# A change to a kernel

A Trainium2 kernel in Tile. Each change is traced through the code before it is run; then its result is given, and at the end why.

## The inputs

From the reference program:

~~~python
D_MODEL = 1024
BATCH = 1
SEQ = 512
DEPTH = 2
GRID_W = 64
CTX_LEN = 256
SSD_HEADS = 16
SSD_HEAD_DIM = 64
SSD_INNER = SSD_HEADS * SSD_HEAD_DIM
SSD_GROUPS = 2
SSD_STATE = 128
SSD_CONV = 5
SSD_CHUNK = 128
SSD_XBC = SSD_INNER + 2 * SSD_GROUPS * SSD_STATE
HG_HEADS = 8
HG_DK = 128
HG_DV = D_MODEL // HG_HEADS
HG_INNER_K = HG_HEADS * HG_DK
HG_INNER_V = HG_HEADS * HG_DV
HG_CHUNK = 64
IN_SIZES = (SSD_INNER, SSD_XBC, 2 * SSD_HEADS, HG_INNER_K, 2 * HG_INNER_K, HG_INNER_V, HG_INNER_V)
IN_TOTAL = sum(IN_SIZES)
MIX_OUT = SSD_INNER + HG_INNER_V
CONF_KERNEL = 31
D_FF = 2816
FFN_CONV = 3
N_EVEN = (DEPTH + 1) // 2
N_ODD = DEPTH // 2
ALPHA = (2 * DEPTH) ** 0.25
BETA = (8 * DEPTH) ** -0.25
EPS = 1e-5
F32 = jnp.float32
kernel_name = 'hybrid_ssd_hgrn2_conformer_dit_trunk'
_first_inputs = setup_inputs
_narrow_inputs = setup_inputs
~~~

The reference program's inputs, by name, type and shape:

~~~text
x: float32 [1, 512, 1024]
c: float32 [1, 1024]
ctx: float32 [1, 256, 1024]
c_ctx: float32 [1024]
ada_w: float32 [2, 1024, 6144]
ada_b: float32 [2, 6144]
post_ln_g: float32 [2, 2, 1024]
post_ln_b: float32 [2, 2, 1024]
mix_w_in: float32 [1, 1024, 7712]
ssd_conv_w: float32 [1, 5, 1536]
ssd_conv_b: float32 [1, 1536]
ssd_dt_bias: float32 [1, 2, 16]
ssd_a_log: float32 [1, 2, 16]
ssd_d: float32 [1, 16]
ssd_norm_w: float32 [1, 1024]
hg_lb_raw: float32 [1, 1024]
hg_norm_w: float32 [1, 1024]
mix_w_out: float32 [1, 2048, 1024]
conf_w1: float32 [1, 1024, 2048]
conf_b1: float32 [1, 2048]
conf_dw_w: float32 [1, 31, 1024]
conf_dw_b: float32 [1, 1024]
conf_ln_g: float32 [1, 1024]
conf_ln_b: float32 [1, 1024]
conf_w2: float32 [1, 1024, 1024]
conf_b2: float32 [1, 1024]
ffn_w_up: float32 [2, 1024, 5632]
ffn_conv_w: float32 [2, 3, 3, 2816]
ffn_conv_b: float32 [2, 2816]
ffn_w_down: float32 [2, 2816, 1024]
~~~

## The kernel

This version passes the check below. Parts that the changes do not touch are left out, as marked.

~~~python
from contextlib import ExitStack, nullcontext
import numpy as np
import concourse.bass as bass
import concourse.tile as tile
from concourse import mybir
F32 = mybir.dt.float32
F32R = mybir.dt.float32r
BF16 = mybir.dt.bfloat16
I32 = mybir.dt.int32
AF = mybir.ActivationFunctionType
ALU = mybir.AluOpType
AX = mybir.AxisListType
PSUM = bass.MemoryType.PSUM
P = 128
D = 1024
KT = D // P
T = 512
TC = 256
NCH = T // P
NCC = TC // P
H = 16
HD = 64
GH = 8
DFF = 2816
FT = DFF // P
DEPTH = 2
GW = 64
GR = T // GW
ALPHA = (2 * DEPTH) ** 0.25
EPS = 1e-5
KC = 31
C_Z = 0
C_XS = 1024
C_B = 2048
C_C = 2304
C_DT = 2560
C_Q = 2592
C_F = 3616
C_V = 5664
C_G = 6688
GRP = 3
HALVES = ((0, T // 2), (T // 2, T))
def weight_blocks():
    order = []
    def fm(w, col, kt=KT):
        order.extend((w, k * P, col) for k in range(kt))
    def tm(w, col, n, kt=KT):
        order.extend((w, k * P, col + j * P) for k in range(kt) for j in range(n))
    for k in range(KT):
        order.extend(("win", k * P, c) for c in (C_C, C_C + P, C_B, C_B + P, C_Q, C_Q + P))
    for i in range(3):
        tm("win", C_Z + i * 2 * P, 2)
    for i in range(2):
        fm("win", C_B + i * P)
    for g in range(2):
        for i in range(4):
            fm("win", C_XS + (g * 4 + i) * P)
        if g == 0:
            for i in range(3, 4):
                tm("win", C_Z + i * 2 * P, 2)
    for hp in range(4):
        tm("win", C_V + hp * 2 * P, 2)
        for h in (2 * hp, 2 * hp + 1):
            if h >= 2:
                fm("win", C_Q + h * P)
            fm("win", C_F + h * P)
            fm("win", C_F + (8 + h) * P)
    for half in range(2):
        tm("win", C_G + half * 512, 4)
    order.extend(("wout", k * P, i * P) for k in range(16) for i in range(5))
    for i in range(5, KT):
        fm("wout", i * P, 16)
    def pairs(w, second, n):
        cols = [c for i in range(n) for c in (second + i * P, i * P)]
        order.extend((w, k * P, c) for k in range(KT) for c in cols[:GRP])
        for c in cols[GRP:]:
            fm(w, c)
    def ffn(layer):
        pairs(f"up{layer}", DFF, FT)
        for i in range(KT):
            fm(f"dn{layer}", i * P, FT)
    ffn(0)
    pairs("cw1", D, KT)
    order.extend(("cw2", k * P, i * P) for k in range(KT) for i in range(5))
    for i in range(5, KT):
        fm("cw2", i * P)
    ffn(1)
    return order
ORDER = weight_blocks()
WB = 8
NWT = (len(ORDER) + WB - 1) // WB
PCOL = {}
def _cols():
    n = 0
    for name, cnt in (
        ("adab", DEPTH * 6 * 8), ("plg", 32), ("plb", 32), ("xcw", 60), ("xcb", 12), ("snw", 8), ("hnw", 8),
        ("cb1", 16), ("cdw", KC * 8), ("cdb", 8), ("clg", 8), ("clb", 8), ("cb2", 8),
        ("fcw", DEPTH * 9 * FT), ("fcb", DEPTH * FT),
    ):
        PCOL[name] = n
        n += cnt
    return n
NPC = _cols()
R_C, R_CC, R_DTB, R_AL, R_D = 0, 1024, 2048, 2080, 2112
NROW = 2128
def ap(t, off, dims):
    a = t[:]
    return bass.AP(tensor=a.tensor, offset=a.offset + off, ap=[list(a.ap[0])] + [list(d) for d in dims])
class Stop(Exception):
    pass
class Net:
    def __init__(self, tc, A, O, dbg=None, upto=None):
        self.tc, self.nc, self.A, self.O = tc, tc.nc, A, O
        self.dbg, self.upto = dbg or {}, upto
        self.es = ExitStack()
        self.stacks = []
        self.wpos = 0
        self.wtiles = []
        self.after = None
    def stack(self):
        s = ExitStack()
        self.stacks.append(s)
        return s
    def pool(self, name, bufs=1, space=None, side=None):
        kw = {"space": space} if space is not None else {}
        if side:
            kw["side"] = side
        return self.tc.tile_pool(name=name, bufs=bufs, reuse_waits="tile", **kw)
    def dump(self, name, t):
        if name in self.dbg:
            self.nc.sync.dma_start(out=self.dbg[name], in_=t)
    LA = 2
    def _wload(self):
        i = len(self.wtiles)
        nc = self.nc
        raw = self.wraw.tile([P, WB * P], F32, tag="wraw", name=f"wraw{i}")
        nc.sync.dma_start(out=raw, in_=self.A["wst"][i])
        hi = self.whi.tile([P, WB * P], F32R, tag="whi", name=f"whi{i}")
        nc.scalar.copy(hi, raw)
        lo = self.wlo.tile([P, WB * P], F32R, tag="wlo", name=f"wlo{i}")
        nc.vector.tensor_tensor(out=lo, in0=raw, in1=hi.bitcast(F32), op=ALU.subtract)
        self.wtiles.append((hi, lo))
    def wblock(self, expect, n=1):
        p = self.wpos
        assert ORDER[p] == expect, (ORDER[p], expect)
        self.wpos += n
        i, j = divmod(p, WB)
        assert j + n <= WB
        self.prefetch(i + 1 + self.LA)
        hi, lo = self.wtiles[i]
        return hi[:, j * P:(j + n) * P], lo[:, j * P:(j + n) * P]
    def prefetch(self, upto=None):
        if upto is None:
            upto = -(-self.wpos // WB) + 3
        while len(self.wtiles) < min(NWT, upto):
            self._wload()
    def mm3w(self, ps, w, a, start, stop):
        mm = self.nc.tensor.matmul
        mm(ps, w[0], a[0], start=start, stop=False)
        mm(ps, w[0], a[1], start=False, stop=False)
        mm(ps, w[1], a[0], start=False, stop=stop)
    def mm3a(self, ps, a, w, start, stop):
        mm = self.nc.tensor.matmul
        mm(ps, a[0], w[0], start=start, stop=False)
        mm(ps, a[0], w[1], start=False, stop=False)
        mm(ps, a[1], w[0], start=False, stop=stop)
    def fm(self, pool, w, col, act, kt=KT, tag="mm", n=T, also=None):
        ps = pool.tile([P, n], F32, tag=tag, name="ps")
        ps2 = pool.tile([P, also[1]], F32, tag=tag, name="ps2") if also else None
        blocks = [self.wblock((w, k * P, col)) for k in range(kt)]
        for k in range(kt):
            self.mm3w(ps, blocks[k], act(k), k == 0, k == kt - 1)
        if also:
            for k in range(kt):
                self.mm3w(ps2, blocks[k], also[0](k), k == 0, k == kt - 1)
        return (ps, ps2) if also else ps
    def pc(self, name, i):
        c = PCOL[name] + i
        return self.pcol[:, c:c + 1]
    def rsqrt(self, y, v, tmp, itmp):
        ve = self.nc.vector
        ve.tensor_scalar(out=itmp, in0=v.bitcast(I32), scalar1=1, scalar2=None, op0=ALU.logical_shift_right)
        ve.tensor_scalar(out=y.bitcast(I32), in0=itmp, scalar1=-1.0, scalar2=float(0x5F3759DF), op0=ALU.mult, op1=ALU.add)
        for _ in range(3):
            ve.tensor_tensor(out=tmp, in0=y, in1=y, op=ALU.mult)
            ve.scalar_tensor_tensor(out=tmp, in0=tmp, scalar=-0.5, in1=v, op0=ALU.mult, op1=ALU.mult)
            ve.scalar_tensor_tensor(out=y, in0=tmp, scalar=1.5, in1=y, op0=ALU.add, op1=ALU.mult)
    def ada(self, layer, j, i, cond=None, out=None, raw=None):
        nc = self.nc
        n = layer * 48 + j * 8 + i
        if raw is None:
            raw = self.adap.tile([P, D], F32, tag="ada", name=f"ada{n}")
            nc.sync.dma_start(out=raw, in_=self.A["adaw"][n])
        col = self.mod[:, n:n + 1] if out is None else out
        junk = self.adap.tile([P, D], BF16, tag="junk", name="junk", bufs=2)
        nc.vector.tensor_tensor_reduce(out=junk, in0=raw, in1=self.sc if cond is None else cond, scale=1.0,
                                       scalar=self.pc("adab", n), op0=ALU.mult, op1=ALU.add, accum_out=col)
        return raw
    def ada_some(self, n):
        with self.tc.issue_after(self.after.ins) if self.after is not None else nullcontext():
            for _ in range(n):
                if self.ada_todo:
                    self.ada(*self.ada_todo.pop(0))
    def modc(self, layer, j, i=None):
        b = layer * 48 + j * 8
        return self.mod[:, b:b + 8] if i is None else self.mod[:, b + i:b + i + 1]
    def run(self):
        nc, tc, es, A = self.nc, self.tc, self.es, self.A
        with es:
            cst = es.enter_context(self.pool("cst"))
            self.cst = cst
            self.pcol = cst.tile([P, NPC], F32, name="pcol")
            self.mod = cst.tile([P, DEPTH * 48], F32, name="mod")
            self.tri = cst.tile([P, 5 * P], F32, name="tri")
            self.ident = self.tri[:, 0:P]
            self.le, self.ge, self.gt, self.lt = (self.tri[:, (1 + i) * P:(2 + i) * P] for i in range(4))
            self.ones = cst.tile([P, P], F32, name="ones")
            self.sc = cst.tile([P, D], F32, name="sc")
            self.tb2 = cst.tile([P, 8], F32, name="tb2")
# ... lines 220 to 234 left out
    def stop(self, name):
        if self.upto == name:
            raise Stop
    def modulated(self, x, s1, sh, hi, lo, tmp):
        nc = self.nc
        nc.scalar.activation(out=hi, in_=x, func=AF.Identity, bias=sh, scale=s1)
        nc.vector.tensor_scalar(out=tmp, in0=x, scalar1=s1, scalar2=sh, op0=ALU.mult, op1=ALU.add)
        nc.vector.tensor_tensor(out=lo, in0=tmp, in1=hi.bitcast(F32), op=ALU.subtract)
    def conv5(self, ps, n, ci, tmps, out=None):
        nc = self.nc
        acc = tmps.tile([P, n], F32, tag=f"cacc{n}", name="cacc")
        nc.scalar.activation(out=acc, in_=ps, func=AF.Identity, bias=self.pc("xcb", ci), scale=self.pc("xcw", 2 * 12 + ci))
        for tap in (0, 1, 3, 4):
            d = tap - 2
            t0, t1 = max(0, -d), n - max(0, d)
            nc.vector.scalar_tensor_tensor(out=acc[:, t0:t1], in0=ps[:, t0 + d:t1 + d], scalar=self.pc("xcw", tap * 12 + ci),
                                           in1=acc[:, t0:t1], op0=ALU.mult, op1=ALU.add)
        out = acc if out is None else out
        nc.scalar.activation(out=out, in_=acc, func=AF.Silu)
        return out
    def to_tokens(self, src, dst, n, mi):
        nc = self.nc
        pt = mi.tile([P, n, P], F32, tag="mi", name="pt")
        for c in range(n):
            nc.tensor.transpose(pt[:, c, :], src[:, c * P:(c + 1) * P], self.ident)
        nc.scalar.copy(dst, pt)
    def mixer(self):
# ... lines 262 to 264 left out
        hhi = h0.tile([P, KT, T], F32R, name="hhi")
        hlo = h0.tile([P, KT, T], F32R, name="hlo")
        bc = mx.enter_context(self.pool("bc"))
        y = bc.tile([P, NCH, D], F32, name="y")
        gq = self.stack()
        hc = gq.enter_context(self.pool("hc"))
        chi = hc.tile([P, KT, TC], F32R, name="chi")
        clo = hc.tile([P, KT, TC], F32R, name="clo")
        act = lambda k: (hhi[:, k, :], hlo[:, k, :])
        actc = (lambda k: (chi[:, k, :], clo[:, k, :]), TC)
        acth = lambda k, c: ((hhi[:, k, c * P:(c + 1) * P], hlo[:, k, c * P:(c + 1) * P]) if c < NCH else
                             (chi[:, k, (c - NCH) * P:(c - NCH + 1) * P], clo[:, k, (c - NCH) * P:(c - NCH + 1) * P]))
        qs = hc.tile([P, 2, T], F32, name="qs")
        rows = hc.tile([P, NROW - R_DTB], F32, name="rows")
        ss = self.stack()
        sz = ss.enter_context(self.pool("sz")).tile([P, NCH, D], F32, name="sz")
        bp = ss.enter_context(self.pool("bp"))
        bfm = bp.tile([P, 2, T], F32, name="bfm")
        cfm = bp.tile([P, 2, T], F32, name="cfm")
        btok = bp.tile([P, 2, NCH + NCC, P], F32, name="btok")
        smod = self.cst.tile([P, 24], F32, name="smod")
        modx = self.cst.tile([P, 16], F32, name="modx")
        st = self.stack()
        tmps = st.enter_context(self.pool("st", 2))
        KEEP = 4
        self.adap = st.enter_context(self.pool("adap", 2 * KEEP + 2))
        raws = {}
        with self.pool("pst", 1, PSUM) as pst, self.pool("pst2", 2, PSUM) as mi0:
            scc = tmps.tile([P, D], F32, name="scc", bufs=1)
            nc.scalar.activation(out=self.sc, in_=self.sc, func=AF.Silu)
            banks = [pst.tile([P, T], F32, name=f"b{m}") for m in range(6)]
            cols = (C_C, C_C + P, C_B, C_B + P, C_Q, C_Q + P)
            for k in range(KT):
                raws[k] = self.ada(0, 1, k), self.ada(0, 0, k)
                xk = tmps.tile([P, T], F32, tag="xk", name="xk", bufs=3)
                dma = nc.sync.dma_start(out=xk, in_=A["xT"][k])
                nc.vector.tensor_scalar_add(smod[:, k:k + 1], self.modc(0, 1, k), 1.0)
                tmp = tmps.tile([P, T], F32, tag="htmp", name="htmp")
                self.modulated(xk, smod[:, k:k + 1], self.modc(0, 0, k), hhi[:, k, :], hlo[:, k, :], tmp)
                for m in range(6):
                    self.mm3w(banks[m], self.wblock(("win", k * P, cols[m])), act(k), k == 0, k == KT - 1)
            with self.tc.issue_after(dma.ins):
                nc.sync.dma_start(out=self.pcol[:, DEPTH * 48:], in_=A["pcol"][:, DEPTH * 48:])
# ... lines 308 to 315 left out
            for k in reversed(range(KT)):
                kept = raws[k] if k >= KT - KEEP else (None, None)
                self.ada(0, 1, k, scc, modx[:, 8 + k:9 + k], kept[0])
                self.ada(0, 0, k, scc, modx[:, k:k + 1], kept[1])
                xk = tmps.tile([P, TC], F32, tag="xk", name="xk", bufs=3)
                nc.sync.dma_start(out=xk, in_=A["ctxT"][k])
                nc.vector.tensor_scalar_add(smod[:, 8 + k:9 + k], modx[:, 8 + k:9 + k], 1.0)
                tmp = tmps.tile([P, TC], F32, tag="htmp", name="htmp")
# ... lines 324 to 335 left out
        mm = psx.enter_context(self.pool("mm", 3, PSUM))
# ... lines 337 to 339 left out
        dx = self.stack()
        dts = self.dt_stage(act, actc, sp, dx.enter_context(self.pool("dtx", 1)), mm, mi, rows)
        dx.close()
        tmps = ss.enter_context(self.pool("sst", 2))
        dt, a, ef, dtot, wdec = dts
        self.dump("dt", dt)
        for g in range(2):
            ps = mm.tile([P, TC], F32, tag="mm", name="ps")
            for k in range(KT):
                self.mm3w(ps, self.wblock(("win", k * P, C_B + g * P)), actc[0](k), k == 0, k == KT - 1)
            bcf = self.conv5(ps, TC, 8 + g, tmps)
            self.to_tokens(bcf, btok[:, g, NCH:, :], NCC, mi)
        for g in range(2):
            xct = sp.tile([P, NCC, 512], F32, tag="xct", name="xct")
            for i in range(4):
                ps, ps2 = self.fm(mm, "win", C_XS + (g * 4 + i) * P, act, also=actc)
                xf = self.conv5(ps, T, g * 4 + i, tmps)
                self.to_tokens(xf, y[:, :, (g * 4 + i) * P:(g * 4 + i + 1) * P], NCH, mi)
# ... lines 358 to 368 left out
        o = ox.enter_context(self.pool("o", side="right")).tile([P, NCH, D], F32, name="o")
        gl = self.stack()
        gp = gl.enter_context(self.pool("gla", 1))
        self.msk = gp.tile([P, 7 * P], I32, name="msk")
        nc.sync.dma_start(out=self.msk, in_=A["msk"])
        gd = gl.enter_context(self.pool("gla2", 2))
        for hp in range(4):
            v = gd.tile([P, NCH + NCC, 2 * P], F32, tag="v", name="v")
            blocks = [self.wblock(("win", k * P, C_V + hp * 2 * P), 2) for k in range(KT)]
            for c in range(0, NCH + NCC, 2):
                ps = mm.tile([P, 2, 2 * P], F32, tag="mm", name="psv")
                for j in range(2):
                    for k in range(KT):
                        self.mm3a(ps[:, j, :], acth(k, c + j), blocks[k], k == 0, k == KT - 1)
                nc.scalar.copy(v[:, c:c + 2, :], ps)
            for h in (2 * hp, 2 * hp + 1):
                self.gla(h, v[:, :, (h % 2) * P:(h % 2 + 1) * P], act, actc, qs, o, gp, gd, mm, lv, mi)
        self.dump("o", o)
        gl.close()
# ... lines 388 to 391 left out
    def dt_stage(self, act, actc, sp, sx, mm, mi, rows):
        nc = self.nc
        NC6 = NCH + NCC
        wd = sx.tile([P, KT, 32], F32, name="wd")
        nc.gpsimd.dma_start(out=wd, in_=self.A["wdt"])
        wh = sx.tile([P, KT, 32], F32R, name="wh")
        wl = sx.tile([P, KT, 32], F32R, name="wl")
        nc.scalar.copy(wh, wd)
        nc.vector.tensor_tensor(out=wl, in0=wd, in1=wh.bitcast(F32), op=ALU.subtract)
        dfm = sx.tile([32, T + TC], F32, name="dfm")
        for a_, n, off in ((act, T, 0), (actc[0], TC, T)):
            ps = mm.tile([P, n], F32, tag="mm", name="ps")
            for k in range(KT):
                self.mm3w(ps[:32, :], (wh[:, k, :], wl[:, k, :]), a_(k), k == 0, k == KT - 1)
            nc.scalar.copy(dfm[:, off:off + n], ps[:32, :])
        pt = mi.tile([P, NC6, 32], F32, tag="mi", name="ptd")
        for c in range(NC6):
            nc.tensor.transpose(pt[:, c, :], dfm[:, c * P:(c + 1) * P], self.ident[:32, :32])
        x = sx.tile([P, NC6, 32], F32, name="dtx")
        nc.vector.tensor_tensor(out=x, in0=pt, in1=ap(rows, 0, [[0, NC6], [1, 32]]), op=ALU.add)
        e = sx.tile([P, NC6, 32], F32, name="dte")
        z = sx.tile([P, NC6, 32], F32, name="dtz")
        pw = sx.tile([P, NC6, 32], F32, name="dtp")
# ... lines 415 to 425 left out
        dt = sp.tile([P, NC6, 2, H], F32, name="dt")
        nc.vector.scalar_tensor_tensor(out=dt[:].rearrange("p c d h -> p c (d h)"), in0=pw, scalar=2.0, in1=x, op0=ALU.mult, op1=ALU.add)
        ea = sx.tile([P, 32], F32, name="ea")
        nc.scalar.activation(out=ea, in_=rows[:, R_AL - R_DTB:R_AL - R_DTB + 32], func=AF.Exp)
        a = sp.tile([P, NC6, 2, H], F32, name="a")
# ... lines 431 to 433 left out
        p1 = mi.tile([P, 4, NC6, H], F32, tag="mi", name="p1")
        p2 = mi.tile([P, 2, NC6, H], F32, tag="mi", name="p2")
# ... lines 436 to 440 left out
        ef = sp.tile([P, 4, NC6, H], F32, name="ef")
        dtot = sp.tile([P, 2, NC6, H], F32, name="dtot")
        nc.scalar.activation(out=ef, in_=p1, func=AF.Exp)
        nc.scalar.activation(out=dtot, in_=p2, func=AF.Exp)
        wdec = sp.tile([P, 2, NC6, H], F32, name="wdec")
# ... lines 446 to 450 left out
    def zproj(self, i, sz, acth, pool, tag):
        blocks = [self.wblock(("win", k * P, C_Z + i * 2 * P), 2) for k in range(KT)]
        for c in range(0, NCH, 2):
            ps = pool.tile([P, 2, 2 * P], F32, tag=tag, name="psz")
            for j in range(2):
                for k in range(KT):
                    self.mm3a(ps[:, j, :], acth(k, c + j), blocks[k], k == 0, k == KT - 1)
            self.nc.scalar.activation(out=sz[:, c:c + 2, i * 2 * P:(i + 1) * 2 * P], in_=ps, func=AF.Silu)
    def rstd(self, pool, ssq, n, cnt):
        v, r, t = (pool.tile([P, n], F32, tag=f"{x}{n}", name=x) for x in ("v", "r", "t"))
        it = pool.tile([P, n], I32, tag=f"i{n}", name="it")
        self.nc.vector.tensor_scalar(out=v, in0=ssq, scalar1=1.0 / cnt, scalar2=EPS, op0=ALU.mult, op1=ALU.add)
        self.rsqrt(r, v, t, it)
        return r
    def ssd(self, g, y, xct, bfm, cfm, btok, dts, rows, sz, sp, tmps, lv, mi):
        nc = self.nc
        dt, a, ef, dtot, wdec = dts
        NC6 = NCH + NCC
        ch = lambda t, d, c: t[:, d, c, g * GH:(g + 1) * GH]
        heads = lambda t: t.rearrange("p (h d) -> p h d", h=GH)
        def bch(t, n):
            return bass.AP(tensor=t.tensor, offset=t.offset, ap=[list(t.ap[0]), [1, t.shape[1]], [0, n]])
        def weigh(c, d):
            src = y[:, c, g * 512:(g + 1) * 512] if c < NCH else xct[:, c - NCH, :]
            xd = tmps.tile([P, 512], F32, tag="xd", name="xd")
            nc.vector.tensor_tensor(out=heads(xd[:]), in0=heads(src), in1=bch(ch(wdec, d, c), HD), op=ALU.mult)
            return xd
        def carry(new, old, u, d, c):
            tmp = tmps.tile([P, 512], F32, tag="ctmp", name="ctmp", bufs=1)
            nc.vector.tensor_tensor(out=heads(tmp[:]), in0=heads(old), in1=bch(ch(dtot, d, c), HD), op=ALU.mult)
            nc.vector.tensor_tensor(out=new, in0=tmp, in1=u, op=ALU.add)
        sb = sp.tile([P, NCH, 512], F32, tag="sb", name="sb")
        sf = tmps.tile([P, 512], F32, tag="sf", name="sf")
        for d, dst in ((0, sf[:]), (1, sb[:, NCH - 1, :])):
            u = mi.tile([P, 512], F32, tag="mi", name="u0")
# ... lines 486 to 489 left out
        for c in range(NCH - 1, 0, -1):
            u = mi.tile([P, 512], F32, tag="mi", name="u")
            nc.tensor.matmul(u, btok[:, g, c, :], weigh(c, 1), start=True, stop=True)
            carry(sb[:, c - 1, :], sb[:, c, :], u, 1, c)
        pcb = lv.tile([P, NCH, P], F32, tag="lv", name="pcb")
        for c in range(NCH):
            nc.tensor.matmul(pcb[:, c, :], bfm[:, g, c * P:(c + 1) * P], cfm[:, g, c * P:(c + 1) * P], start=True, stop=True)
        cbm = sp.tile([P, 2, NCH, P], F32, tag="cbm", name="cbm")
# ... lines 498 to 500 left out
        ssq = tmps.tile([P, NCH], F32, tag="ssq", name="ssq")
        for c in range(NCH):
            yp = mi.tile([P, 512], F32, tag="mi", name="yp")
            for hq in range(2):
                h0 = g * GH + hq * 4
                r = tmps.tile([P, 2, 4, P], F32, tag="r", name="r", bufs=1)
                seg = lv.tile([P, 4, P], F32, tag="lv", name="seg")
# ... lines 508 to 512 left out
                e = tmps.tile([P, 4, P], F32, tag="e", name="e")
                nc.scalar.activation(out=e, in_=seg, func=AF.Exp)
                w = tmps.tile([P, 4, P], F32, tag="w", name="w")
# ... lines 516 to 520 left out
                for j in range(4):
                    hh = hq * 4 + j
                    nc.tensor.matmul(yp[:, hh * HD:(hh + 1) * HD], e[:, j, :], y[:, c, (g * GH + hh) * HD:(g * GH + hh + 1) * HD], start=True, stop=True)
            xd = weigh(c, 0) if c < NCH - 1 else None
            offs = []
            for d in range(2):
                po = mi.tile([P, 512], F32, tag="mi", name="po")
                nc.tensor.matmul(po, cfm[:, g, c * P:(c + 1) * P], sf if d == 0 else sb[:, c, :], start=True, stop=True)
                t = tmps.tile([P, 512], F32, tag="yo", name="yo")
# ... lines 530 to 539 left out
            if xd is not None:
                u = mi.tile([P, 512], F32, tag="mi", name="u")
                nc.tensor.matmul(u, btok[:, g, c, :], xd, start=True, stop=True)
                sf2 = tmps.tile([P, 512], F32, tag="sf", name="sf")
# ... lines 544 to 549 left out
    def gla(self, h, v, act, actc, qs, o, gp, gd, mm, lv, mi):
        nc = self.nc
        TT = nc.vector.tensor_tensor
        f = gd.tile([P, 2, T], F32, tag="f", name="f")
        kq = gd.tile([P, 4, T], F32, tag="kq", name="kq")
        fc = gd.tile([P, 2, TC], F32, tag="fc", name="fc", bufs=1)
        kc = gd.tile([P, 2, TC], F32, tag="kc", name="kc", bufs=1)
        q = qs[:, h % 2, :]
        if h >= 2:
            ps = self.fm(mm, "win", C_Q + h * P, act)
            nc.scalar.activation(out=q, in_=ps, func=AF.Silu)
        for d in range(2):
            ps, ps2 = self.fm(mm, "win", C_F + (8 * d + h) * P, act, also=actc)
            nc.scalar.activation(out=f[:, d, :], in_=ps, func=AF.Sigmoid)
            nc.scalar.activation(out=kq[:, d, :], in_=ps, func=AF.Sigmoid, scale=-1.0)
# ... lines 565 to 567 left out
        while m < TC:
# ... lines 569 to 571 left out
            if n > 2:
                t2 = gp.tile([P, 2, n // 2], F32, tag=f"tc{n}", name="tc")
# ... lines 574 to 577 left out
        s = gp.tile([P, 2, NCH, P], F32, tag="s", name="s")
        pk = mi.tile([P, 2 * NCC, P], F32, tag="mi", name="pk")
# ... lines 580 to 582 left out
        kt = gp.tile([P, 2 * NCC, P], F32, tag="kt", name="ktc", bufs=2)
        nc.scalar.copy(kt, pk)
        pu = mi.tile([P, 2, P], F32, tag="mi", name="pu")
        for d in range(2):
            for c in range(NCC):
                nc.tensor.matmul(pu[:, d, :], kt[:, d * NCC + c, :], v[:, NCH + c, :], start=c == 0, stop=c == NCC - 1)
            nc.scalar.copy(s[:, d, 0 if d == 0 else NCH - 1, :], pu[:, d, :])
        p = gd.tile([P, NCH, P], F32, tag="p", name="p")
        kd = gp.tile([P, T], F32, tag="kg", name="kd", bufs=2)
        TT(out=kd, in0=kq[:, 0, :], in1=kq[:, 1, :], op=ALU.add)
        ps = lv.tile([P, NCH, P], F32, tag="lv", name="lev")
# ... lines 594 to 599 left out
        while m < P:
            nb = T // (2 * m)
            kg = gp.tile([P, T], F32, tag="kg", name="kg", bufs=2)
            nc.scalar.copy(ap(kg, 0, [[2 * m, nb], [m, 2], [1, m]]), ap(kq, 0, [[2 * m, nb], [T + m, 2], [1, m]]))
            ps = lv.tile([P, NCH, P], F32, tag="lv", name="lev")
# ... lines 605 to 614 left out
            t2 = gp.tile([P, 2, n // 2], F32, tag=f"t{n}", name="t")
            TT(out=t2, in0=t[:, :, 0::2], in1=t[:, :, 1::2], op=ALU.mult)
            t, n, m, lev = t2, n // 2, m * 2, lev + 1
        for d in range(2):
            cs = list(range(NCH - 1)) if d == 0 else list(range(NCH - 1, 0, -1))
            pk = mi.tile([P, NCH, P], F32, tag="mi", name="pk")
            kt = gp.tile([P, NCH, P], F32, tag="kt", name="kt", bufs=2)
            for c in cs:
                nc.tensor.transpose(pk[:, c, :], kq[:, d, c * P:(c + 1) * P], self.ident)
            lo = min(cs)
            nc.scalar.copy(kt[:, lo:lo + NCH - 1, :], pk[:, lo:lo + NCH - 1, :])
            pu = mi.tile([P, NCH, P], F32, tag="mi", name="pu")
            for c in cs:
                nc.tensor.matmul(pu[:, c, :], kt[:, c, :], v[:, c, :], start=True, stop=True)
            for c in cs:
                nc.vector.scalar_tensor_tensor(out=s[:, d, c + 1 if d == 0 else c - 1, :], in0=s[:, d, c, :], scalar=t[:, d, c:c + 1],
                                               in1=pu[:, c, :], op0=ALU.mult, op1=ALU.add)
        po = mi.tile([P, NCH, P], F32, tag="mi", name="po")
# ... lines 633 to 638 left out
    def merge(self, mx, ox, y, o, acth):
        nc = self.nc
        TT = nc.vector.tensor_tensor
        op = self.stack()
        mp = op.enter_context(self.pool("mop"))
        ohi = mp.tile([P, 16, T], F32R, name="ohi")
        olo = mp.tile([P, 16, T], F32R, name="olo")
# ... lines 646 to 648 left out
        mm = ps_.enter_context(self.pool("mm", 5, PSUM))
        mi = ps_.enter_context(self.pool("mi", 3, PSUM))
        def proj(base, half):
            bk = [mm.tile([P, 512], F32, tag="mm", name="psz") for _ in range(NCH)]
            for k in range(KT):
                w = self.wblock(("win", k * P, base + half * 512), 4)
                for c in range(NCH):
                    self.mm3a(bk[c], acth(k, c), w, k == 0, k == KT - 1)
            return bk
        def emit(src, wname, half, off):
            for i in range(4):
                pt = mi.tile([P, NCH, P], F32, tag="mi", name="pt")
                for c in range(NCH):
                    nc.tensor.transpose(pt[:, c, :], src[:, c, half * 512 + i * P:half * 512 + (i + 1) * P], self.ident)
                col = self.pc(wname, half * 4 + i)
                n = off + half * 4 + i
                nc.scalar.activation(out=ohi[:, n, :], in_=pt[:].rearrange("p c t -> p (c t)"), func=AF.Identity, scale=col)
                nc.vector.scalar_tensor_tensor(out=olo[:, n, :], in0=pt[:].rearrange("p c t -> p (c t)"), scalar=col,
                                               in1=ohi[:, n, :].bitcast(F32), op0=ALU.mult, op1=ALU.subtract)
        for half in range(2):
            emit(y, "snw", half, 0)
        so = tm.tile([P, NCH * 8], F32, tag="so", name="so")
        for c in range(NCH):
            for half in range(2):
                sq = tm.tile([P, 512], F32, tag="sg", name="sq")
# ... lines 674 to 676 left out
        for half in range(2):
            self.ada_some(4)
            bk = proj(C_G, half)
            for c in range(NCH):
                oc = o[:, c, half * 512:(half + 1) * 512]
                oh = oc.rearrange("p (h d) -> p h d", h=4)
                TT(out=oh, in0=oh, in1=ap(r, c * 8 + half * 4, [[1, 4], [0, P]]), op=ALU.mult)
                sg = tm.tile([P, 512], F32, tag="sg", name="sg")
                nc.scalar.activation(out=sg, in_=bk[c], func=AF.Silu)
                TT(out=oc, in0=oc, in1=sg, op=ALU.mult)
            emit(o, "hnw", half, 8)
        self.dump("mo", ohi.bitcast(F32))
        ps_.close()
        self.stop("merge")
        ox.close()
        es = self.es
        self.x = es.enter_context(self.pool("x", side="right")).tile([P, KT, T], F32, name="x")
        self.work = es.enter_context(self.pool("work", 4, side="right"))
        self.mm = es.enter_context(self.pool("mm", 5, PSUM))
        self.lnps = es.enter_context(self.pool("lnps", 1, PSUM))
        for k in range(KT):
            nc.sync.dma_start(out=self.x[:, k, :], in_=self.A["xT"][k])
            nc.scalar.mul(self.x[:, k, :], self.x[:, k, :], ALPHA)
        ln = self.ln_start()
        bk = [self.mm.tile([P, T], F32, tag="mm", name="psg") for _ in range(5)]
        for k in range(16):
            for i in range(5):
                self.mm3w(bk[i], self.wblock(("wout", k * P, i * P)), (ohi[:, k, :], olo[:, k, :]), k == 0, k == 15)
        self.ada_some(99)
        for i in range(5):
            self.ln_add(ln, i, self.residual(bk[i], 0, 2, i))
        self.project(ln, "wout", lambda k: (ohi[:, k, :], olo[:, k, :]), 16, 0, 2, 1, first=5)
        assert not self.ada_todo
        op.close()
        mx.close()
        self.adap = es.enter_context(self.pool("adap", 2, side="right"))
        self.ada_todo = [(0, 5, i) for i in range(8)] + [(1, j, i) for j in (2, 1, 0, 4, 3, 5) for i in range(8)]
        self.post(ln, 0, 0)
    def project(self, ln, w, act, kt, layer, j, tail, then=None, first=0):
        for i in range(first, KT - tail):
            ps = self.fm(self.mm, w, i * P, act, kt=kt)
            self.ln_add(ln, i, self.residual(ps, layer, j, i))
            if then:
                then(i)
        last = range(KT - tail, KT)
        blocks = {i: [self.wblock((w, k * P, i * P)) for k in range(kt)] for i in last}
        ln.append([])
        for t0, t1 in HALVES:
            for i in last:
                ps = self.mm.tile([P, t1 - t0], F32, tag="mm", name="psh")
                for k in range(kt):
                    self.mm3w(ps, blocks[i][k], [a[:, t0:t1] for a in act(k)], k == 0, k == kt - 1)
                self.ln_add(ln, i, self.residual(ps, layer, j, i, t0, t1), t0, t1)
            ln[3].append(self.ln_stats(ln, t0, t1))
    def residual(self, ps, layer, j, i, t0=0, t1=T):
        r = self.x[:, i, t0:t1]
        self.nc.vector.scalar_tensor_tensor(out=r, in0=ps, scalar=self.modc(layer, j, i), in1=r, op0=ALU.mult, op1=ALU.add)
        return self.x[:, i, :]
    def ln_start(self):
        a1 = self.work.tile([P, T], F32, tag="a1", name="a1", bufs=1)
        a2 = self.work.tile([P, T], F32, tag="a2", name="a2", bufs=1)
        return [a1, a2, {}]
    def ln_add(self, ln, i, r, t0=0, t1=T):
        nc = self.nc
        a1, a2, rs = ln[:3]
        first = i == 0
        if t0 == 0:
            rs[i] = r
        r = r[:, t0:t1]
        if first:
            nc.scalar.activation(out=a2[:, t0:t1], in_=r, func=AF.Square)
            return
        sq = self.work.tile([P, t1 - t0], F32, tag="t", name="sq")
        nc.scalar.activation(out=sq, in_=r, func=AF.Square)
        nc.vector.tensor_tensor(out=a1[:, t0:t1], in0=(rs[0] if i == 1 else a1)[:, t0:t1], in1=r, op=ALU.add)
        nc.vector.tensor_tensor(out=a2[:, t0:t1], in0=a2[:, t0:t1], in1=sq, op=ALU.add)
    def ln_stats(self, ln, t0, t1):
        nc = self.nc
        a1, a2, rs = ln[:3]
        n = (t1 - t0) // P
        sm = self.lnps.tile([P, 2 * n], F32, tag="sm", name="sm")
        for j, a in enumerate((a1, a2)):
            for c in range(n):
                nc.tensor.matmul(sm[:, j * n + c:j * n + c + 1], a[:, t0 + c * P:t0 + (c + 1) * P], self.ones[:, 0:1], start=True, stop=True)
        sw = lambda name, w, dt=F32: self.work.tile([P, w], dt, tag=f"{name}{w}", name=name, bufs=2)
        st, v, r, tmp, it = sw("st", 2 * n), sw("v", n), sw("rs", n), sw("vt", n), sw("vi", n, I32)
        nc.vector.tensor_scalar_mul(st, sm, 1.0 / D)
        mu = st[:, 0:n]
        nc.vector.tensor_tensor(out=tmp, in0=mu, in1=mu, op=ALU.mult)
        nc.vector.scalar_tensor_tensor(out=v, in0=st[:, n:], scalar=EPS, in1=tmp, op0=ALU.add, op1=ALU.subtract)
        pb = self.lnps.tile([P, 2, t1 - t0], F32, tag="pb", name="pb", bufs=2 if n < NCH else 1)
        for c in range(n):
            nc.tensor.transpose(pb[:, 0, c * P:(c + 1) * P], ap(st, c, [[0, P]]), self.ident)
        self.rsqrt(r, v, tmp, it)
        for c in range(n):
            nc.tensor.transpose(pb[:, 1, c * P:(c + 1) * P], ap(r, c, [[0, P]]), self.ident)
        return pb
    def ln_normed(self, ln, pb, i, t0, t1, pool):
        n = pool.tile([P, t1 - t0], F32, tag="t", name="n")
        self.nc.vector.tensor_tensor(out=n, in0=ln[2][i][:, t0:t1], in1=pb[:, 0, :], op=ALU.subtract)
        self.nc.vector.tensor_tensor(out=n, in0=n, in1=pb[:, 1, :], op=ALU.mult)
        return n
    def group(self, w, cols):
        pss = [self.mm.tile([P, T], F32, tag="mm", name="psg") for _ in cols]
        blocks = [[self.wblock((w, k * P, c)) for c in cols] for k in range(KT)]
        for t0, t1 in HALVES:
            for k in range(KT):
                a = [x[:, t0:t1] for x in self.act(k)]
                for ps, b in zip(pss, blocks[k]):
                    self.mm3w(ps[:, t0:t1], b, a, k == 0, k == KT - 1)
        return pss
    def split(self, x, hi, lo):
        nc = self.nc
        nc.scalar.copy(hi, x)
        nc.vector.tensor_tensor(out=lo, in0=x, in1=hi.bitcast(F32), op=ALU.subtract)
    def post(self, ln, layer, which):
        nc = self.nc
        V = nc.vector
        b = (layer * 2 + which) * 8
        pg, pb = (self.pcol[:, PCOL[n] + b:PCOL[n] + b + 8] for n in ("plg", "plb"))
        last = layer == DEPTH - 1 and which == 1
        if not last:
            nl = layer + which
            sh, sc = (self.modc(nl, j) for j in ((3, 4) if which == 0 else (0, 1)))
            cg, cb, ag, ab = (self.work.tile([P, 8], F32, tag=n, name=n, bufs=1) for n in ("cg", "cb", "ag", "ab"))
            V.scalar_tensor_tensor(out=cg, in0=sc, scalar=1.0, in1=pg, op0=ALU.add, op1=ALU.mult)
            V.scalar_tensor_tensor(out=cb, in0=sc, scalar=1.0, in1=pb, op0=ALU.add, op1=ALU.mult)
            V.tensor_tensor(out=cb, in0=cb, in1=sh, op=ALU.add)
            V.tensor_scalar_mul(ag, pg, ALPHA)
            V.tensor_scalar_mul(ab, pb, ALPHA)
            if which == 1:
                V.tensor_tensor(out=self.tb2, in0=self.pcol[:, PCOL["cb2"]:PCOL["cb2"] + 8], in1=self.modc(nl, 2), op=ALU.mult)
                V.tensor_tensor(out=ab, in0=ab, in1=self.tb2, op=ALU.add)
            self.hx = self.stack()
            hp = self.hx.enter_context(self.pool("h1"))
            hhi = hp.tile([P, KT, T], F32R, name="h1hi")
            hlo = hp.tile([P, KT, T], F32R, name="h1lo")
            self.act = lambda k: (hhi[:, k, :], hlo[:, k, :])
        self.prefetch()
        if last:
            op = self.es.enter_context(self.pool("out", 8))
        for (t0, t1), p in zip(HALVES, ln[3]):
            for i in range(KT):
                if last:
                    n = self.ln_normed(ln, p, i, t0, t1, op)
                    nc.scalar.activation(out=n, in_=n, func=AF.Identity, scale=pg[:, i:i + 1], bias=pb[:, i:i + 1])
                    nc.sync.dma_start(out=self.O["out"][i][:, t0:t1], in_=n)
                    continue
                d = self.x[:, i, t0:t1]
                V.tensor_tensor(out=d, in0=d, in1=p[:, 0, :], op=ALU.subtract)
                n = self.work.tile([P, t1 - t0], F32, tag="t", name="n")
                V.scalar_tensor_tensor(out=n, in0=d, scalar=cg[:, i:i + 1], in1=p[:, 1, :], op0=ALU.mult, op1=ALU.mult)
                h = hhi[:, i, t0:t1]
                nc.scalar.activation(out=h, in_=n, func=AF.Identity, bias=cb[:, i:i + 1])
                self.after = V.scalar_tensor_tensor(out=hlo[:, i, t0:t1], in0=n, scalar=cb[:, i:i + 1], in1=h.bitcast(F32),
                                                    op0=ALU.add, op1=ALU.subtract)
        if not last:
            self.rest = (ln[3], ag, ab)
        self.dump(f"x{layer}{which}", self.x)
    def next_x(self, n):
        nc = self.nc
        pbs, ag, ab = self.rest
        for i in range(n * KT // 4, (n + 1) * KT // 4):
            for (t0, t1), p in zip(HALVES, pbs):
                d = self.x[:, i, t0:t1]
                nc.vector.scalar_tensor_tensor(out=d, in0=d, scalar=ag[:, i:i + 1], in1=p[:, 1, :], op0=ALU.mult, op1=ALU.mult)
            nc.scalar.activation(out=self.x[:, i, :], in_=self.x[:, i, :], func=AF.Identity, bias=ab[:, i:i + 1])
    def ffn(self, layer):
        nc = self.nc
        fx = self.stack()
        gp = fx.enter_context(self.pool("g"))
        ghi = gp.tile([P, FT, T], F32R, name="ghi")
        glo = gp.tile([P, FT, T], F32R, name="glo")
        grid = lambda t: t[:].rearrange("p (r c) -> p r c", r=GR)
        cols = [c for i in range(FT) for c in (DFF + i * P, i * P)]
        ready = self.group(f"up{layer}", cols[:GRP])
        nxt = lambda c: ready.pop(0) if ready else self.fm(self.mm, f"up{layer}", c, self.act)
        for i in range(FT):
            pg = nxt(DFF + i * P)
            pv = nxt(i * P)
            acc = self.work.tile([P, T], F32, tag="t", name="acc")
            wcol = lambda dy, dx: self.pc("fcw", (layer * 9 + dy * 3 + dx) * FT + i)
            nc.scalar.activation(out=acc, in_=pg, func=AF.Identity, scale=wcol(1, 1), bias=self.pc("fcb", layer * FT + i))
            for dy in range(3):
                for dx in range(3):
                    if dy == dx == 1:
                        continue
                    r0, r1 = max(0, 1 - dy), GR - max(0, dy - 1)
                    c0, c1 = max(0, 1 - dx), GW - max(0, dx - 1)
                    o = grid(acc)[:, r0:r1, c0:c1]
                    nc.vector.scalar_tensor_tensor(out=o, in0=grid(pg)[:, r0 + dy - 1:r1 + dy - 1, c0 + dx - 1:c1 + dx - 1],
                                                   scalar=wcol(dy, dx), in1=o, op0=ALU.mult, op1=ALU.add)
            nc.scalar.activation(out=acc, in_=acc, func=AF.Gelu)
            nc.vector.tensor_tensor(out=acc, in0=acc, in1=pv, op=ALU.mult)
            self.split(acc, ghi[:, i, :], glo[:, i, :])
            if 1 <= i <= 4:
                self.next_x(i - 1)
            self.ada_some(1 if i % 3 else 2)
        ln = self.ln_start()
        self.project(ln, f"dn{layer}", lambda k: (ghi[:, k, :], glo[:, k, :]), FT, layer, 5, 1, lambda i: self.ada_some(4))
        fx.close()
        self.hx.close()
        self.post(ln, layer, 1)
        self.stop(f"ffn{layer}")
    def conformer(self):
        nc = self.nc
        PAD = 16
        cx = self.stack()
        cp = cx.enter_context(self.pool("cf"))
        ct = cx.enter_context(self.pool("cft", 2))
        cdw = self.pcol[:, PCOL["cdw"]:PCOL["cdw"] + KC * 8]
        whi = cp.tile([P, KC * 8], F32R, name="cwhi")
        wlo = cp.tile([P, KC * 8], F32R, name="cwlo")
        self.split(cdw, whi, wlo)
        cr = cp.tile([P, KT, T], F32, name="cr")
        ln = self.ln_start()
        cols = [c for i in range(KT) for c in (D + i * P, i * P)]
        ready = self.group("cw1", cols[:GRP])
        nxt = lambda c: ready.pop(0) if ready else self.fm(self.mm, "cw1", c, self.act)
        for ip in range(0, KT, 2):
            us = []
            for i in (ip, ip + 1):
                pg = nxt(D + i * P)
                pa = nxt(i * P)
                sg = self.work.tile([P, T], F32, tag="t", name="sg")
                nc.scalar.activation(out=sg, in_=pg, func=AF.Sigmoid, bias=self.pc("cb1", 8 + i))
                u = ct.tile([P, T], F32, tag="u", name="u", bufs=4)
                nc.vector.scalar_tensor_tensor(out=u, in0=pa, scalar=self.pc("cb1", i), in1=sg, op0=ALU.add, op1=ALU.mult)
                uhi = ct.tile([P, T + 2 * PAD], F32R, tag="uhi", name="uhi", bufs=4)
                ulo = ct.tile([P, T + 2 * PAD], F32R, tag="ulo", name="ulo", bufs=4)
# ... lines 907 to 915 left out
            for i, (u, uhi, ulo) in zip((ip, ip + 1), us):
                nc.scalar.activation(out=cr[:, i, :], in_=u, func=AF.Identity, scale=self.pc("cdw", mid * 8 + i), bias=self.pc("cdb", i))
                pc = self.mm.tile([P, T], F32, tag="mm", name="pc")
                for n, tap in enumerate(pet):
                    d = tap - mid
                    wc = slice(tap * 8 + i, tap * 8 + i + 1)
                    dhi = ct.tile([P, P], F32R, tag="dhi", name="dhi", bufs=4)
                    dlo = ct.tile([P, P], F32R, tag="dlo", name="dlo", bufs=4)
                    nc.scalar.mul(dhi, self.ident, whi[:, wc].bitcast(F32))
                    nc.scalar.mul(dlo, self.ident, wlo[:, wc].bitcast(F32))
                    s = slice(PAD + d, PAD + d + T)
                    self.mm3w(pc, (dhi, dlo), (uhi[:, s], ulo[:, s]), n == 0, n == len(pet) - 1)
                pcs.append(pc)
            for tap in range(KC):
# ... lines 930 to 934 left out
                    acc = cr[:, i, :]
                    nc.vector.scalar_tensor_tensor(out=acc[:, t0:t1], in0=u[:, t0 + d:t1 + d], scalar=self.pc("cdw", tap * 8 + i),
                                                   in1=acc[:, t0:t1], op0=ALU.mult, op1=ALU.add)
            for pc, i in zip(pcs, (ip, ip + 1)):
                nc.vector.tensor_tensor(out=cr[:, i, :], in0=cr[:, i, :], in1=pc, op=ALU.add)
            for i in (ip, ip + 1):
                self.ln_add(ln, i, cr[:, i, :])
        shi = cp.tile([P, KT, T], F32R, name="shi")
        slo = cp.tile([P, KT, T], F32R, name="slo")
        pbs = [self.ln_stats(ln, t0, t1) for t0, t1 in HALVES]
        self.prefetch()
        bk = [self.mm.tile([P, T], F32, tag="mm", name="psg") for _ in range(5)]
        for k in range(KT):
            for (t0, t1), p in zip(HALVES, pbs):
                n = self.ln_normed(ln, p, k, t0, t1, self.work)
                nc.scalar.activation(out=n, in_=n, func=AF.Silu, scale=self.pc("clg", k), bias=self.pc("clb", k))
                self.split(n, shi[:, k, t0:t1], slo[:, k, t0:t1])
            for i in range(5):
                self.mm3w(bk[i], self.wblock(("cw2", k * P, i * P)), (shi[:, k, :], slo[:, k, :]), k == 0, k == KT - 1)
        ln = self.ln_start()
        for i in range(5):
            self.ln_add(ln, i, self.residual(bk[i], 1, 2, i))
        self.project(ln, "cw2", lambda k: (shi[:, k, :], slo[:, k, :]), KT, 1, 2, 2, first=5)
        cx.close()
        self.hx.close()
        self.post(ln, 1, 0)
        self.stop("conf")
    PE_TAPS = tuple(tuple(t for t in range(n) if t != KC // 2) for n in (10, 10, 12, 17))
def build(tc, A, O, dbg=None, upto=None):
    Net(tc, A, O, dbg, upto).run()
def layout(inp):
    f = {k: np.asarray(v) for k, v in inp.items()}
    mats = {"win": f["mix_w_in"][0], "wout": f["mix_w_out"][0], "cw1": f["conf_w1"][0], "cw2": f["conf_w2"][0]}
    for l in range(DEPTH):
        mats[f"up{l}"] = f["ffn_w_up"][l]
        mats[f"dn{l}"] = f["ffn_w_down"][l]
    wst = np.zeros((NWT, P, WB * P), np.float32)
    for n, (w, r, c) in enumerate(ORDER):
        i, j = divmod(n, WB)
        wst[i, :, j * P:(j + 1) * P] = mats[w][r:r + P, c:c + P]
    out = {"wst": wst}
    out["adaw"] = np.ascontiguousarray(f["ada_w"].transpose(0, 2, 1)).reshape(DEPTH * 48, P, D)
    out["xT"] = np.ascontiguousarray(f["x"][0].T).reshape(KT, P, T)
    out["ctxT"] = np.ascontiguousarray(f["ctx"][0].T).reshape(KT, P, TC)
    out["wdt"] = np.ascontiguousarray(mats["win"][:, C_DT:C_DT + 32].reshape(KT, P, 32).transpose(1, 0, 2))
    col = lambda v: v.reshape(-1, P).T
    parts = [
        col(f["ada_b"]), col(f["post_ln_g"]), col(f["post_ln_b"]), col(f["ssd_conv_w"][0]), col(f["ssd_conv_b"][0]),
        col(f["ssd_norm_w"][0]), col(f["hg_norm_w"][0]), col(f["conf_b1"][0]), col(f["conf_dw_w"][0]), col(f["conf_dw_b"][0]),
# ... lines 984 to 986 left out
    assert out["pcol"].shape == (P, NPC)
    out["rows"] = np.concatenate([f["c"][0], f["c_ctx"], f["ssd_dt_bias"][0].ravel(), f["ssd_a_log"][0].ravel(), f["ssd_d"][0]])[None]
    s, t = np.arange(P)[:, None], np.arange(P)[None, :]
    out["tri"] = np.concatenate([(s == t), (s <= t), (s >= t), (s > t), (s < t)], 1).astype(np.float32)
    out["msk"] = np.concatenate([((s // m) ^ (t // m)) == 1 for m in (1, 2, 4, 8, 16, 32, 64)], 1).astype(np.int32)
    return out
def kernel(**inputs):
    import concourse.bacc as bacc
    from concourse.bass_utils import run_bass_kernel_spmd
    arrays = layout(inputs)
    nc = bacc.Bacc("TRN2", target_bir_lowering=False, num_devices=1)
    A = {k: nc.dram_tensor(k, v.shape, mybir.dt.from_np(v.dtype), kind="ExternalInput").ap() for k, v in arrays.items()}
    O = {"out": nc.dram_tensor("out", (KT, P, T), F32, kind="ExternalOutput").ap()}
    with tile.TileContext(nc) as tc:
        build(tc, A, O)
    res = run_bass_kernel_spmd(nc, [arrays], core_ids=[0])
    out = np.asarray(res.results[0]["out"])
    return np.ascontiguousarray(out.reshape(D, T).T)[None]
~~~

## The check

Each version is built for the chip and then run in the instruction-level simulator with its race detector on. The run must end, and the outputs must be finite and agree with the reference within bounds. A version can fail by a data race, a semaphore race, a deadlock, NaN or inf, wrong values, a read of memory that it has not written, or a refusal by the build. The simulator fills memory that was never written with NaN and refuses most reads of bytes that still belong to an earlier tile. Tile gives a tile its slot at its first write; tiles of one tag take their slots in the order in which the code first writes them, while other ready work may be reordered; a deadlock over slots is found when the kernel is built.

## Change 1, to the kernel above

~~~diff
--- before.py
+++ after.py
@@ -39,6 +39,8 @@
 C_V = 5664
 C_G = 6688
 GRP = 3
+NW1, NC1 = 5, 5
+TAIL_W, TAIL_D, TAIL_C = 3, 2, 3
 HALVES = ((0, T // 2), (T // 2, T))
 def weight_blocks():
     order = []
@@ -67,9 +69,14 @@
             fm("win", C_F + (8 + h) * P)
     for half in range(2):
         tm("win", C_G + half * 512, 4)
-    order.extend(("wout", k * P, i * P) for k in range(16) for i in range(5))
-    for i in range(5, KT):
-        fm("wout", i * P, 16)
+    order.extend(("wout", k * P, i * P) for k in range(16) for i in range(NW1))
+    def rest(w, first, tail, kt):
+        for i in range(first, KT - tail):
+            fm(w, i * P, kt)
+        for _ in HALVES:
+            for i in range(KT - tail, KT):
+                fm(w, i * P, kt)
+    rest("wout", NW1, TAIL_W, 16)
     def pairs(w, second, n):
         cols = [c for i in range(n) for c in (second + i * P, i * P)]
         order.extend((w, k * P, c) for k in range(KT) for c in cols[:GRP])
@@ -77,13 +84,11 @@
             fm(w, c)
     def ffn(layer):
         pairs(f"up{layer}", DFF, FT)
-        for i in range(KT):
-            fm(f"dn{layer}", i * P, FT)
+        rest(f"dn{layer}", 0, TAIL_D, FT)
     ffn(0)
     pairs("cw1", D, KT)
-    order.extend(("cw2", k * P, i * P) for k in range(KT) for i in range(5))
-    for i in range(5, KT):
-        fm("cw2", i * P)
+    order.extend(("cw2", k * P, i * P) for k in range(KT) for i in range(NC1))
+    rest("cw2", NC1, TAIL_C, KT)
     ffn(1)
     return order
 ORDER = weight_blocks()
@@ -698,14 +703,14 @@
             nc.sync.dma_start(out=self.x[:, k, :], in_=self.A["xT"][k])
             nc.scalar.mul(self.x[:, k, :], self.x[:, k, :], ALPHA)
         ln = self.ln_start()
-        bk = [self.mm.tile([P, T], F32, tag="mm", name="psg") for _ in range(5)]
+        bk = [self.mm.tile([P, T], F32, tag="mm", name="psg") for _ in range(NW1)]
         for k in range(16):
-            for i in range(5):
+            for i in range(NW1):
                 self.mm3w(bk[i], self.wblock(("wout", k * P, i * P)), (ohi[:, k, :], olo[:, k, :]), k == 0, k == 15)
         self.ada_some(99)
-        for i in range(5):
+        for i in range(NW1):
             self.ln_add(ln, i, self.residual(bk[i], 0, 2, i))
-        self.project(ln, "wout", lambda k: (ohi[:, k, :], olo[:, k, :]), 16, 0, 2, 1, first=5)
+        self.project(ln, "wout", lambda k: (ohi[:, k, :], olo[:, k, :]), 16, 0, 2, TAIL_W, first=NW1)
         assert not self.ada_todo
         op.close()
         mx.close()
@@ -719,13 +724,12 @@
             if then:
                 then(i)
         last = range(KT - tail, KT)
-        blocks = {i: [self.wblock((w, k * P, i * P)) for k in range(kt)] for i in last}
         ln.append([])
         for t0, t1 in HALVES:
             for i in last:
                 ps = self.mm.tile([P, t1 - t0], F32, tag="mm", name="psh")
                 for k in range(kt):
-                    self.mm3w(ps, blocks[i][k], [a[:, t0:t1] for a in act(k)], k == 0, k == kt - 1)
+                    self.mm3w(ps, self.wblock((w, k * P, i * P)), [a[:, t0:t1] for a in act(k)], k == 0, k == kt - 1)
                 self.ln_add(ln, i, self.residual(ps, layer, j, i, t0, t1), t0, t1)
             ln[3].append(self.ln_stats(ln, t0, t1))
     def residual(self, ps, layer, j, i, t0=0, t1=T):
@@ -873,7 +877,7 @@
                 self.next_x(i - 1)
             self.ada_some(1 if i % 3 else 2)
         ln = self.ln_start()
-        self.project(ln, f"dn{layer}", lambda k: (ghi[:, k, :], glo[:, k, :]), FT, layer, 5, 1, lambda i: self.ada_some(4))
+        self.project(ln, f"dn{layer}", lambda k: (ghi[:, k, :], glo[:, k, :]), FT, layer, 5, TAIL_D, lambda i: self.ada_some(5))
         fx.close()
         self.hx.close()
         self.post(ln, layer, 1)
@@ -943,18 +947,18 @@
         slo = cp.tile([P, KT, T], F32R, name="slo")
         pbs = [self.ln_stats(ln, t0, t1) for t0, t1 in HALVES]
         self.prefetch()
-        bk = [self.mm.tile([P, T], F32, tag="mm", name="psg") for _ in range(5)]
+        bk = [self.mm.tile([P, T], F32, tag="mm", name="psg") for _ in range(NC1)]
         for k in range(KT):
             for (t0, t1), p in zip(HALVES, pbs):
                 n = self.ln_normed(ln, p, k, t0, t1, self.work)
                 nc.scalar.activation(out=n, in_=n, func=AF.Silu, scale=self.pc("clg", k), bias=self.pc("clb", k))
                 self.split(n, shi[:, k, t0:t1], slo[:, k, t0:t1])
-            for i in range(5):
+            for i in range(NC1):
                 self.mm3w(bk[i], self.wblock(("cw2", k * P, i * P)), (shi[:, k, :], slo[:, k, :]), k == 0, k == KT - 1)
         ln = self.ln_start()
-        for i in range(5):
+        for i in range(NC1):
             self.ln_add(ln, i, self.residual(bk[i], 1, 2, i))
-        self.project(ln, "cw2", lambda k: (shi[:, k, :], slo[:, k, :]), KT, 1, 2, 2, first=5)
+        self.project(ln, "cw2", lambda k: (shi[:, k, :], slo[:, k, :]), KT, 1, 2, TAIL_C, first=NC1)
         cx.close()
         self.hx.close()
         self.post(ln, 1, 0)
~~~

### Trace

1. The diff, in order.
- Constants `NW1, NC1 = 5, 5` and `TAIL_W, TAIL_D, TAIL_C = 3, 2, 3` are added.
- `weight_blocks`: the tails of "wout", "dn" and "cw2" go through `rest`, which lists the tail columns once per half.
- `merge`: named constants; the tail goes from 1 to 3.
- `project`: the `blocks` dict goes, and each `psh` matmul group calls `wblock` itself. This touches tags `wraw`, `whi`, `wlo` and `mm`.
- `ffn`: the tail goes from 1 to 2, and the callback from `ada_some(4)` to `ada_some(5)`.
- `conformer`: named constants; the tail goes from 2 to 3.

2. Does the new list agree with the consumption order? `rest` emits `range(first, KT - tail)` with kt blocks each, then for each half i over the tail and k over kt. `project` runs `fm` over `range(first, KT - tail)`, then half, i, k. For wout: first 5, tail 3, `range(5, 5)` is empty, then columns 5, 6, 7 twice with 16 blocks each. For dn: columns 0..5 once, 6 and 7 twice with 22 blocks. For cw2: 5, 6, 7 twice with 8. `assert ORDER[p] == expect` holds throughout. `layout` and `NWT` derive from `ORDER`, so the HBM stream follows. Closed.

3. Does LayerNorm state survive the longer tails? Columns 0..4 (or 0..5 for dn) come first, so `rs[0]` and a1 exist. In the first half `if t0 == 0: rs[i] = r` stores the full row. The second half adds columns 256..511 of a1 and a2, apart from what the first `ln_stats` read. `residual` updates each half of x once. Closed by those slices.

4. PSUM: `mm` has 5 slots, `sm` 1 and `pb` 2, which is 8 banks. wout fills all five `bk`; the `residual` loop reads them before `psh` takes a slot. Six `psh` tiles rotate through five slots, each read by its own `residual`. Each has its own bank and `start` at k == 0. No collision appears.

5. Are all modulation columns made in time? The queue holds 8 + 48 = 56 items. In `ffn(0)` the 22 trips make 8·2 + 14·1 = 30, including the eight (0,5,i) read by `residual`. The callback now runs six times: 6·5 = 30, enough for the remaining 26. Four per call would have given 24. `post(ln, 0, 1)` then finds layer 1 complete. Closed by `ada_some(5)`.

6. Alignment: does `assert j + n <= WB` still hold? All calls with n of 2 or 4 are on "win", ahead of the altered part; win has 48+48+16+64+16+64+48+128+64 = 496 blocks. Everything later uses n = 1. The assertion holds.

7. The weight tile boundaries do move, however. wout takes 80 + 96 = 176, ending at 672; up0 takes 44·8 = 352, ending at 1024 = 128·8. dn0 formerly took 8·22 = 176, a multiple of 8. It now takes 6·22 + 2·2·22 = 220, which is 27·8 + 4. Hence cw1 starts at 1244 = 155·8 + 4. Formerly it started at 1152 = 144·8.

8. What does `group` need there? It collects GRP·KT = 24 blocks, then runs `for t0, t1 in HALVES: for k in range(KT)` over all of them. Positions 1244..1267 lie in tiles 155 (half), 156, 157 and 158 (half): four pairs of (hi, lo), against three before. k = 0's blocks sit in tile 155 and k = 7's in 158. The first half cannot finish without 158; the second half reads 155 again. All four must therefore be resident together. cw1 is 128 blocks and cw2 40 + 48, so `up1` starts at offset 4 too and needs four again.

9. Did the passing code already need four resident? `fm` on dn starting at block 22 touches tiles 2..5, but reads each block once, in order, so early tiles can be released on the way. The old `blocks` dict for dn held blocks 154..175, tiles 19..21: three, reused over both halves. wout's held two, cw2's two. The win `proj` reads its blocks as a stream, and `zproj` and the v blocks reuse two tiles. So three was the largest simultaneous need, and nothing printed proves a fourth slot.

10. The bufs of `whi` and `wlo` are set in left-out lines of `run`, so the count is not printed. The evidence is indirect: `LA = 2` keeps the current tile plus two, and `prefetch` reaches three past the rounded-up position.

11. Does space bound it? Around `ffn`, KiB per partition: ghi and glo 88, h1 32, x 16, a1 and a2 4, tag t 8, adap 8 + 4, cst about 11.5: 171.5. The Trainium skill's SBUF page gives about 208 usable, leaving about 36.5 KiB, or nine 4 KiB weight tiles over wraw, whi and wlo. Three each fits; four, four and one would also just fit. Three therefore agrees with the lookahead and the space, without being proved.

12. With three slots: `_wload` for tile 158 needs the slot of 155. Its release waits for every reader of 155, among them the second-half matmuls of k = 0. Those follow the first-half group in the same banks, whose k = 6 and 7 need 158. That is a cycle: load 158 → release 155 → second half → first half → load 158. Moving the second half's `start=True` ahead would clear the bank's written bits while the first half is open, so this reordering is no sound escape.

13. At offset 4 `prefetch()` in `post` also loads through tile 158 before `group` is traced, which runs into the same slot. With four slots both cases would pass.

14. Forecast: stream order, statistics, modulation and PSUM all close. The risk is the half-tile shift by dn0's 220 blocks, making `group("cw1", ...)` hold four weight tiles where the passing code never needed more than three. With the depth that the lookahead and space suggest, the build should find a slot deadlock; a hidden fourth slot would let it pass.

Verdict before the run: it deadlocks (chance of passing: 30 in 100).

### Result

The version deadlocked.

~~~text
DeadlockException: Deadlock detected!
Tile whi158_10361 (needed by I-10362, InstTensorCopy from kernel.py::144) is waiting for a slot of tag 'whi' of pool 'whi' (bufs=3); all of that tag's slots are held by whi155_10231, whi156_10261, whi157_10291.
Tile uhi_11283 (needed by I-11285, InstMemset from kernel.py::912) is waiting for a slot of tag 'uhi' (without tag= or offset=, a tile's tag is its name) of pool 'cft' (bufs=4); all of that tag's slots are held by uhi_10621, uhi_10664, uhi_10935, uhi_11009.
Tile ulo_11284 (needed by I-11287, InstMemset from kernel.py::912) is waiting for a slot of tag 'ulo' (without tag= or offset=, a tile's tag is its name) of pool 'cft' (bufs=4); all of that tag's slots are held by ulo_10622, ulo_10665, ulo_10936, ulo_11010.
Tile wraw161_10630 (needed by I-10631, InstDMACopy from kernel.py::142) is waiting for a slot of tag 'wraw' of pool 'wraw' (bufs=3); all of that tag's slots are held by wraw158_10359, wraw159_10461, wraw160_10467.
Tile dhi_10708 (needed by I-10710, InstActivation from kernel.py::928) is waiting for a slot of tag 'dhi' (without tag= or offset=, a tile's tag is its name) of pool 'cft' (bufs=4); all of that tag's slots are held by dhi_10680, dhi_10687, dhi_10694, dhi_10701.
Tile dlo_10709 (needed by I-10711, InstActivation from kernel.py::929) is waiting for a slot of tag 'dlo' (without tag= or offset=, a tile's tag is its name) of pool 'cft' (bufs=4); all of that tag's slots are held by dlo_10681, dlo_10688, dlo_10695, dlo_10702.
If the tiles on a line above must be live at the same time, raise bufs= for their tag or give some of them another tag.
  line 1004, in kernel: with tile.TileContext(nc) as tc:
~~~

## Trying a fix

Steps 8 and 12 found this fault; the message's first line supplies the missing count, bufs=3 for `whi`: whi158 waits on whi155, whi156 and whi157. `group` must start on a tile boundary again. Padding the stream there keeps the doubled tails and costs four blocks.

~~~diff
--- before.py
+++ after.py
@@ -79,4 +79,5 @@
     rest("wout", NW1, TAIL_W, 16)
     def pairs(w, second, n):
+        order.extend(order[-1:] * (-len(order) % WB))
         cols = [c for i in range(n) for c in (second + i * P, i * P)]
         order.extend((w, k * P, c) for k in range(KT) for c in cols[:GRP])
@@ -92,6 +93,6 @@
     ffn(1)
     return order
+WB = 8
 ORDER = weight_blocks()
-WB = 8
 NWT = (len(ORDER) + WB - 1) // WB
 PCOL = {}
@@ -782,4 +783,5 @@
         return n
     def group(self, w, cols):
+        self.wpos += -self.wpos % WB
         pss = [self.mm.tile([P, T], F32, tag="mm", name="psg") for _ in cols]
         blocks = [[self.wblock((w, k * P, c)) for c in cols] for k in range(KT)]
~~~

cw1 moves from 1244 to 1248 = 156·8, so its 24 blocks fill tiles 156 to 158. cw1 and cw2 add 128 + 88 = 216 = 27·8, so up1 starts at 1464, also aligned. Tile 155 then has only dn0 readers. The four padding entries repeat a real block, and both sides skip by the same rule. No SBUF or PSUM is added. A second deadlock in the streamed tails, hidden so far, is the remaining risk. Chance of passing: 90 in 100.

The patched version passed the check.

The run confirms that a stream padded before each `group` call builds and passes with three slots; the patched version was not run on a chip. The patch cures the fault: no fourth tile is live over both halves, and no order is added. It adds four entries to `ORDER`, which take `NWT` from 254 to 255 weight tiles, and gives up no part of the change. The padding is computed before every pair stream, so `up1` is covered too. No hunk was run alone.

## Why change 1 failed

The rule that decides the case is that a tile's slot is released only after its last reader. `group` rereads 24 blocks, so with three slots it works only if its first block starts a weight tile, where 24 blocks fill exactly three. Before the change that held by arithmetic: dn0 was a multiple of eight blocks and cw1 began at 1152 = 144·8. No line enforced it.

On a chip. The build stops while the instructions are being ordered, so no program exists and nothing reaches a chip.

The trace in hindsight. The forecast was right. Steps 7, 8 and 12 decided it: the count of 220, the straddled tiles and the cycle over the oldest slot.

Step 10 rested on the left-out pool lines in `run`, and step 11 supported three slots only indirectly; the message settles it with bufs=3 for `whi` and `wraw`, while for `wlo` it prints none. Step 13's "With four slots both cases would pass" was not run, and it leaves out space: with `wraw` at three, four each of `whi` and `wlo` make 44 KiB, where step 11 counts about 36.5 KiB left. The patched version passed with the doubled tails and five columns per callback kept, so the check found no second fault behind the deadlock.

To carry over. When a change alters how many blocks a packed weight stream holds, recompute the offset modulo the tile size for every later consumer that rereads a set of blocks, and compare the tiles it spans with the pool's slots.
